# A change to a kernel

A Trainium2 kernel in Tile for eight cores. Each change is traced through the code before it is run; then its result is given, and at the end why.

## The inputs

From the reference program:

~~~python
D_MODEL = 1024
BATCH = 1
SEQ = 4096
DEPTH = 1
HEAD_DIM = 64
MIX_WIDTH = D_MODEL
ATTN_WIDTH = MIX_WIDTH // 2
ATTN_Q_HEADS = ATTN_WIDTH // HEAD_DIM
ATTN_KV_HEADS = 2
KV_WIDTH = ATTN_KV_HEADS * HEAD_DIM
WINDOW = 128
ATTN_BLOCK = 128
RWKV_WIDTH = MIX_WIDTH // 4
RWKV_HEADS = RWKV_WIDTH // HEAD_DIM
DECAY_LORA = 64
ICLR_LORA = 64
RWKV_LN_EPS = 64e-5
GLA_VAL_WIDTH = MIX_WIDTH // 4
GLA_HEADS = 4
GLA_VAL_DIM = GLA_VAL_WIDTH // GLA_HEADS
GLA_KEY_WIDTH = GLA_VAL_WIDTH // 2
GLA_KEY_DIM = GLA_KEY_WIDTH // GLA_HEADS
GLA_GATE_LORA = 16
GLA_GATE_NORMALIZER = 16.0
GLA_CHUNK = 64
IN_SPLITS = (ATTN_WIDTH, KV_WIDTH, KV_WIDTH, ATTN_WIDTH,
             3 * RWKV_WIDTH, RWKV_WIDTH,
             GLA_KEY_WIDTH, GLA_KEY_WIDTH, GLA_VAL_WIDTH, GLA_VAL_WIDTH)
IN_WIDTH = 2 * ATTN_WIDTH + 2 * KV_WIDTH + 4 * RWKV_WIDTH + 2 * GLA_KEY_WIDTH + 2 * GLA_VAL_WIDTH
NORM_EPS = 1e-6
kernel_name = "hybrid_swa_rwkv7_gla_parallel_heads"
~~~

The reference program's inputs, by name, type and shape, before any split over the cores:

~~~text
x: bfloat16 [1, 4096, 1024]
c: bfloat16 [1, 1024]
ada_w: bfloat16 [1, 1024, 3072]
ada_b: bfloat16 [1, 3072]
norm_pre: bfloat16 [1, 1024]
norm_post: bfloat16 [1, 1024]
w_in: bfloat16 [1, 1024, 3072]
w_out: bfloat16 [1, 1024, 1024]
attn_sinks: bfloat16 [1, 8]
rwkv_mu_rkv: bfloat16 [1, 768]
rwkv_mu_w: bfloat16 [1, 1024]
rwkv_mu_a: bfloat16 [1, 1024]
rwkv_w0: bfloat16 [1, 256]
rwkv_w1: bfloat16 [1, 1024, 64]
rwkv_w2: bfloat16 [1, 64, 256]
rwkv_a0: bfloat16 [1, 256]
rwkv_a1: bfloat16 [1, 1024, 64]
rwkv_a2: bfloat16 [1, 64, 256]
rwkv_k_k: bfloat16 [1, 256]
rwkv_k_a: bfloat16 [1, 256]
rwkv_r_k: bfloat16 [1, 4, 64]
rwkv_ln_w: bfloat16 [1, 256]
rwkv_ln_b: bfloat16 [1, 256]
gla_gk1: bfloat16 [1, 1024, 16]
gla_gk2: bfloat16 [1, 16, 128]
gla_gk_b: bfloat16 [1, 128]
gla_norm_w: bfloat16 [1, 64]
~~~

## The kernel

This version passes the check below. Parts that the changes do not touch are left out, as marked.

~~~python
import numpy as np
import ml_dtypes
from concourse import mybir, bass
from concourse.libnrt import (
    PhysicalAddress,
    get_dma_mask_from_physical,
    logical_to_physical_core_id,
)
BF = mybir.dt.bfloat16
F32 = mybir.dt.float32
U16 = mybir.dt.uint16
A = mybir.AluOpType
# ... lines 13 to 19 left out
def _constants():
    t = np.arange(128)
    ident = np.eye(128)
    blk = (t[:, None] // 64 == t[None, :] // 64).astype(np.float64)
    center = ident - blk / 64.0
# ... lines 25 to 28 left out
    strict = (t64 < s64).astype(np.float64)
    ident2 = (t64 == s64).astype(np.float64)
    gram = np.concatenate([strict_t, incl_t] * 4, axis=1)
# ... lines 32 to 34 left out
    parts = dict(
        ident=ident,
        blk=blk,
        mean_blk=blk / 64.0,
        center=center,
        gram=gram,
        strict=strict,
        ident2=ident2,
# ... lines 43 to 79 left out
def kernel(tc, ins, outs, dbg=None):
# ... lines 81 to 92 left out
    V, S, P, PE = nc.vector, nc.scalar, nc.gpsimd, nc.tensor
    with (
        tc.sbuf_pool(name="wts", bufs=1) as wp,
        tc.sbuf_pool(name="act", bufs=1) as ap,
        tc.sbuf_pool(name="wk", bufs=2) as wk,
# ... lines 98 to 114 stand in the diff
        rows_a = sb([19, 128], BF, "rows_a")
        S.dma_start(out=rows_a[0:8, :], in_=ins["c"][0].rearrange("(r p) -> r p", p=128))
        S.dma_start(out=rows_a[8:16, :], in_=ins["norm_pre"][0].rearrange("(r p) -> r p", p=128))
        S.dma_start(out=rows_a[16:19, :], in_=ins["ada_b"][0].rearrange("(r p) -> r p", p=128))
        cst = sb([128, cst_np.shape[1]], BF, "cst")
        def C(name):
            o, n = offs[name]
            return cst[:, o : o + n]
# ... lines 123 to 125 left out
        for lo, hi in ((1280, 2048), (2304, 2816), (0, 768), (2048, 2304), (2816, 3072), (768, 1280)):
            W[lo, hi] = arena[:, apos : apos + 8 * (hi - lo)].rearrange("p (k n) -> p k n", k=8)
            apos += 8 * (hi - lo)
        def win(k, col, n):
            for (lo, hi), t in W.items():
                if lo <= col and col + n <= hi:
                    return t[:, k, col - lo : col - lo + n]
# ... lines 133 to 135 left out
        TK = w_out_f[:, 0:4096].rearrange("p (a i n) -> p a i n", a=2, i=4)
        X = w_out_f[:, 4096:6144].rearrange("p (a i e n) -> p a i e n", a=2, i=4, e=2)
        GS = arena[:, 24576:28672].rearrange("p (a i n) -> p a i n", a=2, i=4)
# ... lines 139 to 160 left out
        def load_rows(t, base, names, eng):
            pos = 0
            for nm, n in names:
                src = ins[nm][0]
                if nm == "rwkv_r_k":
                    src = src.rearrange("h d -> (h d)")
# ... lines 167 to 171 left out
                else:
                    eng.dma_start(out=t[pos : pos + n, :], in_=src.rearrange("(r p) -> r p", p=128))
# ... lines 174 to 177 left out
        def load_w(lo, hi, eng):
            for (a, b), t in W.items():
                if a <= lo and hi <= b:
                    return eng.dma_start(out=t[:, :, lo - a : hi - a], in_=w_src[:, :, lo:hi])
# ... lines 182 to 187 left out
        Z = sb([128, 2, 8, 4, 64], BF, "Z")
        P.memset(Z[:], 0.0)
        epl = sb([128, 2, 8, 65], BF, "epl")
        P.memset(epl[:, :, :, 0:1], 1.0)
        DBp = sb([128, 2, 8, 128], BF, "DBp")
        P.memset(DBp[:], 0.0)
# ... lines 194 to 196 left out
        P.memset(Mbd[:], 0.0)
        SinBD = sb([128, 2, 128], BF, "SinBD")
        P.memset(SinBD[:], 0.0)
        SgBD = sb([128, 256], BF, "SgBD")
# ... lines 201 to 207 stand in the diff
        ce = sb([128, 8], F32, "ce")
        S.activation(ce[:], pva[:, 0:8], AF.Exp, scale=-1.0)
        V.tensor_scalar_add(ce[:], ce[:], 1.0)
# ... lines 211 to 217 stand in the diff
        ada_mine = sb([128, 3], F32, "ada_mine")
        mine_inst = V.tensor_add(ada_mine[:], ps[:, 0:3], pva[:, 16:19])
        ada_all = sb([128, 8, 3], F32, "ada_all")
        Q = nc.sync
# ... lines 222 to 241 left out
        load(out=w2a[0:64, 0, :], in_=ins["rwkv_w2"][0])
        load(out=w2a[64:128, 1, :], in_=ins["rwkv_a2"][0])
        for lo, hi in ((1280, 1536), (1792, 2048), (2304, 2816), (2048, 2304), (2816, 3072), (768, 1280), (0, 768)):
            after(load_w(lo, hi, Q), gate_dma)
# ... lines 246 to 252 stand in the diff
        def par(nm, j=0):
            o, n = rb[nm]
            return pvb[:, o + j : o + j + 1]
        def parn(nm):
            o, n = rb[nm]
            return pvb[:, o : o + n]
        for u, nm in enumerate(("rwkv_mu_w", "rwkv_mu_a")):
            o, n = rb[nm]
            sl = slice(64 * u, 64 * u + 64)
            V.tensor_tensor(lora_s[:, :, sl], lora1[:, :, sl], pvb[:, o : o + n].unsqueeze(2).to_broadcast([128, 8, 64]), A.mult)
# ... lines 263 to 269 left out
        V.scalar_tensor_tensor(mod[:], ada[:, 8:16], 1.0, pva[:, 8:16], A.add, A.mult)
# ... lines 271 to 275 left out
        for lo, hi in ((0, 2), (2, 5)):
            for i in range(lo, hi):
                src = xt[:, i, :] if i < 4 else xh
                if i % 2 == 0:
                    S.activation(xn[:, i, :], src, AF.Square, accum_out=ssx[:, i : i + 1])
                else:
                    after(V.tensor_tensor_reduce(xn[:, i, :], src, src, 1.0, 0.0, A.mult, A.add, ssx[:, i : i + 1]), mine_inst)
            S.activation(rsx[:, lo:hi], ssx[:, lo:hi], AF.Ln, scale=1.0 / 1024, bias=eps6[:])
            S.activation(rsx[:, lo:hi], rsx[:, lo:hi], AF.Exp, scale=-0.5)
# ... lines 285 to 292 stand in the diff
            if k % 2 == 0:
                V.tensor_scalar(hT[:, k, :], ps[:, 0:640], mod[:, k : k + 1], ada[:, k : k + 1], A.mult, A.add)
# ... lines 295 to 301 stand in the diff
        V.tensor_scalar(omu[:], parn("rwkv_mu_rkv"), -1.0, 1.0, A.mult, A.add)
        hw0 = sb([128, 4], F32, "hw0")
        V.tensor_scalar_mul(hw0[:, 0:2], parn("rwkv_w0"), 0.5)
        V.tensor_scalar_mul(hw0[:, 2:4], parn("rwkv_a0"), 0.5)
# ... lines 306 to 311 left out
        V.tensor_scalar(hka[:, 2:4], parn("rwkv_k_a"), -0.5, 1.0, A.mult, A.add)
# ... lines 313 to 318 left out
        def project(col, n=128, rhs_lo=128, rhs_n=512):
            ps = bank("pA")
# ... lines 321 to 326 left out
            t = S.activation(o, i_, AF.Tanh, **kw)
            for l_ in lastnle:
                after(t, l_)
            tanhs.append(t)
# ... lines 331 to 337 stand in the diff
            mu = par("rwkv_mu_rkv", j)
            S.activation(t1[:, 2:514], ps[:], AF.Copy, scale=mu)
            S.activation(t1[:, 1:2], hp[:, 0:1], AF.Copy, scale=mu)
            V.scalar_tensor_tensor(o, ps[:], omu[:, j : j + 1], t1[:, 1:513], A.mult, A.add)
# ... lines 342 to 351 left out
        alpha = []
        def key(p):
            kraw.append(shift_mix(2 + p, rrk[:, 2 + p, :]))
            V.tensor_scalar_mul(blk2[:, p, :], C("blk"), kk2[:, p : p + 1])
# ... lines 356 to 362 stand in the diff
            if p == 1:
                after(l_, reload)
            rn = wk.tile([128, 512], F32, name="rn", tag="fB")
            e_ = S.activation(rn[:], ssk[:], AF.Exp, scale=-0.5, bias=b15[:, 0:1])
# ... lines 367 to 369 left out
            V.scalar_tensor_tensor(al[:], rn[:], 1e12, kraw[p], A.min, A.mult)
            alpha.append(al)
        key(0)
        ps = bank("pA")
# ... lines 374 to 377 left out
        lmid = sb([128, 512], BF, "lmid")
        S.copy(lmid[64:128, :], ps[64:128, :])
        tanh(lmid[0:64, :], ps[0:64, :])
        tha2 = sb([128, 2, 512], BF, "tha2")
        Dall = sb([128, 2, 8], F32, "Dall")
        hs = -0.5 * float(np.exp(-0.5))
        rr, vv, rt, at, bt, kt, bonus = [], [], [], [], [], [], []
        def project_rv(p):
            rv.append((shift_mix(0 + p, rrk[:, p, :]), shift_mix(4 + p, sb([128, 512], BF, f"vv{p}")[:])))
        rv = []
        lws = []
        for p in range(2):
            ps = bank("pB")
            PE.matmul(ps[:], w2a[:, 0, 128 * p : 128 * p + 128], lmid[:], start=True, stop=True)
            lw = wk.tile([128, 512], F32, name="lw", tag="fA")
            tanh(lw[:], ps[:], scale=0.5, bias=hw0[:, p : p + 1])
            V.tensor_scalar(lw[:], lw[:], hs, hs, A.mult, A.add)
            lws.append(lw)
            ps = bank("pB")
            PE.matmul(ps[:], w2a[:, 1, 128 * p : 128 * p + 128], lmid[:], start=True, stop=True)
            tanh(tha2[:, p, :], ps[:], scale=0.5, bias=hw0[:, 2 + p : 3 + p])
# ... lines 399 to 401 left out
        def prepare(p):
            lw = lws[p]
            bcum = wk.tile([128, 512], F32, name="bcum", tag="fB")
            V.tensor_tensor_scan(bcum[:], C("reset"), lw[:], 0.0, A.mult, A.add)
# ... lines 406 to 408 left out
            after(S.activation(em[:], bcum[:], AF.Exp, scale=-1.0), reload)
            after(S.activation(Dall[:, p, :], b3[:, :, 63], AF.Exp), reload)
            th = tha2[:, p, :]
            r0, v_ = rv[p]
            def chunks(ap_):
                return ap_.rearrange("p (c t) -> p c t", t=64)
            a_ = sb([128, 512], BF, f"at{p}")
            V.scalar_tensor_tensor(chunks(a_[:]), chunks(alpha[p][:]), nkk[:, p : p + 1], epl[:, p, :, 0:64], A.mult, A.mult)
            r_ = sb([128, 512], BF, f"rt{p}")
            V.tensor_mul(chunks(r_[:]), chunks(r0), epl[:, p, :, 1:65])
            for e in range(2):
                sl = slice(64 * e, 64 * e + 64)
                P.tensor_copy(Z[sl, p, :, 2 * e, :], chunks(a_[sl, :]))
                P.tensor_copy(Z[sl, p, :, 2 * e + 1, :], chunks(r_[sl, :]))
            am = wk.tile([128, 512], BF, name="am", tag="bB", bufs=3)
            V.tensor_scalar(am[:], th, hkk[:, p : p + 1], hkk[:, p : p + 1], A.mult, A.add)
            V.tensor_mul(am[:], am[:], alpha[p][:])
            b_ = sb([128, 512], BF, f"bt{p}")
            V.tensor_mul(b_[:], am[:], em[:])
            km = wk.tile([128, 512], BF, name="km", tag="bC", bufs=3)
            V.tensor_scalar(km[:], th, hka[:, p : p + 1], hka[:, 2 + p : 3 + p], A.mult, A.add)
            V.tensor_mul(km[:], km[:], kraw[p])
            k_ = sb([128, 512], BF, f"kt{p}")
            V.tensor_mul(k_[:], km[:], em[:])
            rkk = wk.tile([128, 512], BF, name="rkk", tag="rkk")
            P.tensor_tensor(rkk[:], r0, km[:], A.mult)
            rr.append(r0)
            vv.append(v_)
            rt.append(r_)
            at.append(a_)
            bt.append(b_)
# ... lines 440 to 446 stand in the diff
            bonus.append(bo)
# ... lines 448 to 545 stand in the diff
        def scan(p, tag):
            V.tensor_copy(Pst[:, p, 0, 0:64], C("ident2"))
            for ch in range(8):
                ps = tag()
                for e in range(2):
                    es = slice(64 * e, 64 * e + 64)
                    PE.matmul(ps[es, 0:128], MT[es, p, ch, :], Pst[es, p, ch, :], start=True, stop=True)
                V.scalar_tensor_tensor(Pst[:, p, ch + 1, :], ps[:, 0:128], Dall[:, p, ch : ch + 1], DBp[:, p, ch, :], A.mult, A.add)
            for e in range(2):
                es = slice(64 * e, 64 * e + 64)
                V.tensor_copy(Mbd[es, p, es], Pst[es, p, 8, 0:64])
            ps = tag()
# ... lines 558 to 570 stand in the diff
        gab = wk.tile([128, 512], F32, name="gab", tag="fA")
        S.activation(gab[:], gnz[:], AF.Abs)
        S.activation(gab[:], gab[:], AF.Exp, scale=-1.0)
        gla_ln = S.activation(gab[:], gab[:], AF.Ln, bias=1.0)
        after(gla_ln, reload)
        V.scalar_tensor_tensor(gnz[:], gnz[:], 0.0, gab[:], A.max, A.add)
        ps = project(2304)
        gq = sb([128, 512], BF, "gq")
        S.activation(gq[:], ps[:], AF.Copy, scale=float(32.0**-0.5))
        ps_k = project(2432)
        gkt = sb([128, 512], BF, "gkt")
        S.copy(gkt[:], ps_k[:])
        Vg = sb([128, 4, 256], BF, "Vg")
        for i in range(4):
            ps = bank("pA")
            for k in range(8):
                PE.matmul(ps[:, 0:256], hT[:, k, 128 + 128 * i : 256 + 128 * i], win(k, 2560, 256), start=k == 0, stop=k == 7)
            S.copy(Vg[:, i, :], ps[:, 0:256])
        gb = sb([128, 512], F32, "gb")
        V.tensor_scalar_mul(gnz[:], gnz[:], -1.0 / 16.0)
        V.tensor_tensor_scan(gb[:], ones_c[:, 0:1].to_broadcast([128, 512]), gnz[:], 0.0, A.mult, A.add)
        P.memset(Zq, 0.0)
        gb4 = gb[:].rearrange("p (i t) -> p i t", t=128)
        gd = wk.tile([128, 512], F32, name="gd", tag="fB")[:].rearrange("p (i t) -> p i t", t=128)
        V.tensor_tensor(gd, gb4, gb4[:, :, 63:64].to_broadcast([128, 4, 128]), A.subtract)
        V.tensor_scalar(gd, gd, 80.0, -80.0, A.min, A.max)
        gep = wk.tile([128, 512], BF, name="gep", tag="bC", bufs=3)
        gem = wk.tile([128, 512], BF, name="gem", tag="bB", bufs=3)
        gef = sb([128, 512], BF, "gef")
# ... lines 600 to 607 left out
        gexp.append(S.activation(gem[:], gd.rearrange("p i t -> p (i t)"), AF.Exp, scale=-1.0))
        gexp.append(S.activation(gef[:], gb[:], AF.Exp))
        V.tensor_mul(gkt[:], gkt[:], gem[:])
        for h in range(4):
            hs_ = slice(32 * h, 32 * h + 32)
            eng = V if h % 2 == 0 else P
            eng.tensor_mul(Zq[hs_, :, h, :], gq[hs_, :].rearrange("p (i t) -> p i t", t=128), gep[hs_, :].rearrange("p (i t) -> p i t", t=128))
# ... lines 615 to 628 stand in the diff
            P.tensor_tensor(Gat[:, i, :].rearrange("p (h t) -> p h t", h=4), graw[:].rearrange("p (h t) -> p h t", h=4), C("causal_t").unsqueeze(1).to_broadcast([128, 4, 128]), A.mult)
# ... lines 630 to 636 stand in the diff
            if i == 0:
                V.tensor_scalar_mul(Rf[:], ps[:, 0:64], nxt)
            else:
                V.tensor_tensor(Rf[:], ps[:, 0:64], Rf[:], A.add)
                V.tensor_scalar_mul(Rf[:], Rf[:], nxt)
            V.tensor_copy(Rst[:, i + 1, :], Rf[:])
        V.tensor_copy(xchg[0][:, 192:256], Rf[:])
        V.tensor_copy(xchg[0][:, 256:257], gde[:, 5:6])
# ... lines 645 to 651 stand in the diff
                    o = ps[64 * e : 64 * e + 64, 128 * i : 128 * i + 128]
                    PE.matmul(o, Vg[:, i, 64 * h : 64 * h + 64], Gat[:, i, 128 * h : 128 * h + 128], start=True, stop=i == 0)
                    if i > 0:
                        PE.matmul(o, Rst[:, i, :], Zq[:, i, h, :], start=False, stop=True)
            S.copy(Gloc[:, u, :], ps[:])
# ... lines 657 to 659 left out
        ]
        def exchange(p):
            with tc.collective(replica_groups=GROUPS, shared_outs=[xa[p]], sems=1) as cc:
# ... lines 663 to 674 stand in the diff
                    cs = slice(64 * ch, 64 * ch + 64)
                    PE.matmul(gp[es, cs], Pst[es, p, ch, 0:64], QT[es, p, ch, :], start=True, stop=True)
                    PE.matmul(yp[es, cs], Pst[es, p, ch, 64:128], QT[es, p, ch, :], start=True, stop=True)
            g_ = sb([128, 512], BF, f"GT{p}")
            S.copy(g_[:], gp[:])
            y_ = sb([128, 512], BF, f"Yloc{p}")
            V.tensor_tensor(y_[:], yp[:], Yl[:, p, :, :].rearrange("p c t -> p (c t)"), A.add)
# ... lines 682 to 686 left out
        for lo, n in ((0, 128), (128, 512)):
            ps = project(512, 128, lo, n)
            for g in range(2):
                S.copy(k_aug[0:64, g, lo : lo + n], ps[64 * g : 64 * g + 64, 0:n])
        Va = sb([128, 5, 128], BF, "Va")
        for i in range(5):
            ps = bank("pA")
            for k in range(8):
                PE.matmul(ps[:, 0:128], hT[:, k, 128 * i : 128 * i + 128], win(k, 640, 128), start=k == 0, stop=k == 7)
            S.copy(Va[:, i, :], ps[:, 0:128])
        def q_proj(g):
            ps = project(128 * g)
            for e in range(2):
                S.activation(q_aug[0:64, 2 * g + e, :], ps[64 * e : 64 * e + 64, :], AF.Copy, scale=0.125)
# ... lines 701 to 706 left out
        V.tensor_copy(sk[0:8, :], C("ident")[0:8, 0:8])
        V.tensor_tensor(sk[0:8, :], sk[0:8, :], pvb[0:8, o : o + 1].to_broadcast([8, 8]), A.mult)
        ps = bank("pA")
# ... lines 710 to 712 left out
        exps = []
        table = [reload]
        def texp(*a_, **k_):
# ... lines 716 to 724 stand in the diff
                PE.matmul(prv[:, hs_], lq, k_aug[:, g, 128 * i : 128 * i + 128], start=True, stop=True)
                PE.matmul(cur[:, hs_], lq, k_aug[:, g, 128 * i + 128 : 128 * i + 256], start=True, stop=True)
            V.copy_predicated(cur[:].rearrange("p (h t) -> p h t", h=4), prevm[:].unsqueeze(1).to_broadcast([128, 4, 128]), prv[:].rearrange("p (h t) -> p h t", h=4))
            nm = wk.tile([128, 4], F32, name="nm", tag="nm")
            V.tensor_reduce(nm[:], cur[:].rearrange("p (h t) -> p h t", h=4), AX.X, A.max)
            skg = sinks[:, 4 * g : 4 * g + 4]
            V.tensor_tensor(nm[:], nm[:], skg, A.max)
            es_ = wk.tile([128, 4], F32, name="es", tag="es")
            V.tensor_tensor(es_[:], skg, nm[:], A.subtract)
            V.tensor_scalar_mul(nm[:], nm[:], -1.0)
            texp(es_[:], es_[:], AF.Exp)
            rs = wk.tile([128, 4], F32, name="rs", tag="rs")
            Pm = wk.tile([128, 512], BF, name="Pm", tag="bA", bufs=3)[:].rearrange("p (h t) -> p h t", h=4)
            for h4 in range(4):
                hs_ = slice(128 * h4, 128 * h4 + 128)
                texp(Pm[:, h4, :], cur[:, hs_], AF.Exp, bias=nm[:, h4 : h4 + 1], accum_out=rs[:, h4 : h4 + 1])
# ... lines 741 to 747 stand in the diff
                PE.matmul(pt[:, hs_], Pm[:, h4, :], dg[:, h4, :], start=True, stop=True)
            PT = wk.tile([128, 4, 128], BF, name="PT", tag="PT")
            S.copy(PT[:].rearrange("p h t -> p (h t)"), pt[:])
            PTc = wk.tile([128, 512], BF, name="PTc", tag="bB", bufs=3)[:].rearrange("p (h t) -> p h t", h=4)
# ... lines 752 to 758 stand in the diff
                PE.matmul(o, Va[:, i, 64 * g : 64 * g + 64], PTp[:, e::2, :], start=False, stop=True)
            S.copy(att[:, 2 * g : 2 * g + 2, 128 * i : 128 * i + 128], op[:, 0:256].rearrange("p (u t) -> p u t", u=2))
        Sg = sb([128, 64], F32, "Sg")
        Sga = sb([128, 64], F32, "Sga")
        gDr = sb([128, 8], F32, "gDr")
        def fold_gla():
# ... lines 765 to 767 left out
            for j in range(1, 7):
                V.scalar_tensor_tensor(Sg[:], Sg[:], gDr[:, j : j + 1], xa[0][:, j, 192:256], A.mult, A.add)
                V.scalar_tensor_tensor(Sga[:], Sg[:], tab[:, j + 1 : j + 2], Sga[:], A.mult, A.add)
            for h in range(4):
                hs_ = slice(32 * h, 32 * h + 32)
                V.tensor_copy(SgBD[hs_, 64 * h : 64 * h + 64], Sga[hs_, :])
        def fold_rwkv(p):
# ... lines 775 to 777 left out
            for j in range(1, 7):
                ps = bank("pB")
                PE.matmul(ps[:, 0:64], xa[p][:, j, 0:128], H, start=True, stop=True)
                Hn = sb([128, 64], BF, f"H{p}_{j}")
                V.tensor_tensor(Hn[:], ps[:, 0:64], xa[p][:, j, 128:192], A.add)
                H = Hn[:]
                V.scalar_tensor_tensor(Sacc[:], H, tab[:, j + 1 : j + 2], Sacc[:], A.mult, A.add)
            for e in range(2):
                es = slice(64 * e, 64 * e + 64)
                V.tensor_copy(SinBD[es, p, es], Sacc[es, :])
        epsr = sb([128, 1], F32, "epsr")
        V.memset(epsr[:], 64e-5)
# ... lines 790 to 797 stand in the diff
            else:
                PE.matmul(yp[:], SgBD[:, 128 * (u - 2) : 128 * (u - 2) + 128], qg[:], start=True, stop=False)
# ... lines 800 to 806 stand in the diff
            texp(lr[:], lr[:], AF.Exp, scale=-0.5)
            V.tensor_tensor(un[:, u, :], lr[:], yp[:], A.mult)
        sga = sb([128, 4, 512], BF, "sga")
        sgr = sb([128, 2, 512], BF, "sgr")
        sgg = sb([128, 2, 512], BF, "sgg")
        def gate(col, o):
            ps = project(col)
            S.copy(o, ps[:])
        def silu_gates():
# ... lines 816 to 819 left out
                for e_ in exps:
                    after(a_, e_)
                silus.append(a_)
# ... lines 823 to 849 stand in the diff
        gg_hi = sb([128, 8], BF, "gg_hi")
        gg_lo = sb([128, 8], BF, "gg_lo")
        V.tensor_copy(gg_hi[:], gg[:])
        V.tensor_sub(gg_lo[:], gg[:], gg_hi[:])
        gg_row = sb([128, 1024], BF, "gg_row")
        for hf in range(2):
            ps = bank("pA")
            for k in range(4):
                kk = 4 * hf + k
                PE.matmul(ps[:, 128 * k : 128 * k + 128], gg_hi[:, kk : kk + 1].to_broadcast([128, 128]), C("ident"), start=True, stop=False)
                PE.matmul(ps[:, 128 * k : 128 * k + 128], gg_lo[:, kk : kk + 1].to_broadcast([128, 128]), C("ident"), start=False, stop=True)
            S.copy(gg_row[:, 512 * hf : 512 * hf + 512], ps[:])
        for u in range(4):
            V.tensor_mul(att[:, u, :], att[:, u, :], sga[:, u, :])
        for p in range(2):
            V.scalar_tensor_tensor(un[:, 2 + p, :], un[:, 2 + p, :], hln[:, 4:5], sgg[:, p, :], A.mult, A.mult)
            V.tensor_scalar(un[:, p, :], un[:, p, :], hln[:, p : p + 1], hln[:, 2 + p : 3 + p], A.mult, A.add)
            V.tensor_add(un[:, p, :], un[:, p, :], bonus[p][:])
            V.tensor_mul(un[:, p, :], un[:, p, :], sgr[:, p, :])
# ... lines 869 to 880 stand in the diff
                S.activation(jk[:], ps[:], AF.Square, accum_out=s2[:, hf : hf + 1])
                yps.append(ps)
            s1 = wk.tile([128, 1], F32, name="s1", tag="s1")
            V.tensor_tensor(s1[:], s2[:, 0:1], s2[:, 1:2], A.add)
            texp(s1[:], s1[:], AF.Ln, scale=1.0 / 1024, bias=eps6[:])
            texp(s1[:], s1[:], AF.Exp, scale=-0.5)
            for hf in range(2):
                fs = slice(512 * hf, 512 * hf + 512)
                o1 = wk.tile([128, 512], BF, name="o1", tag="bC", bufs=3)
# ... lines 890 to 899 stand in the diff
        with tc.collective(replica_groups=GROUPS, shared_outs=recv, sems=4) as cc:
            for arm in tc.SwitchCoreId([mybir.EngineType.Pool], n=256):
                r = arm.logical % 8
# ... lines 903 to 918 left out
~~~

## The check

Each version is built for the chip and then run in the instruction-level simulator with its race detector on. The run must end, and the outputs must be finite and agree with the reference within bounds. A version can fail by a data race, a semaphore race, a deadlock, NaN or inf, wrong values, a read of memory that it has not written, or a refusal by the build. The simulator fills memory that was never written with NaN and refuses most reads of bytes that still belong to an earlier tile. Tile gives a tile its slot at its first write; tiles of one tag take their slots in the order in which the code first writes them, while other ready work may be reordered; a deadlock over slots is found when the kernel is built. The race detector takes semaphore waits and drains, with what follows from them, as order. Queue order serves between TensorE's matmuls and transposes, except in the row-tile case below; on another engine it does not order a compute instruction's write after an earlier compute instruction's read, whatever the distance. It also counts as data races, when nothing orders them, two engines on one PSUM bank and 32-partition quadrant, reads included; two matmuls from different row tiles of one tiling mode into one bank and quadrant; and two Pool instructions in which different Q7 cores both read or both write the same 16 partitions, the cores being counted from each operand's start partition. A wait on an engine's compute instruction covers its earlier compute instructions. Most reads of SBUF or PSUM bytes last written under another tensor's name are refused, padding included.

## Change 1, to the kernel above

~~~diff
--- before.py
+++ after.py
@@ -98,17 +98,29 @@
         tc.psum_pool(name="gr", bufs=1) as gr,
     ):
         S.preload_act_table_set("natural_log_exp_and_others")
+        rot = [0]
         def bank(tag):
-            return gr.tile([128, 512], F32, name=tag, tag=tag, bufs=2 if tag[0] == "p" else 1)
-        rot = [0]
-        def lane():
-            rot[0] = (rot[0] + 1) % 4
-            return bank(f"l{rot[0]}")
+            if tag == "pB":
+                rot[0] ^= 1
+                tag = f"t{rot[0]}"
+            if tag == "g":
+                rot[0] ^= 1
+                if rot[0]:
+                    return wide(0)[:, 0:512]
+                tag = "t0"
+            return gr.tile([128, 512], F32, name=tag, tag=tag, bufs=2 if tag == "pA" else 1)
+        def wide(p):
+            return gr.tile([128, 1024], F32, name=f"w{p}", tag=f"w{p}", bufs=1)
+        def pair(p):
+            if p == 2:
+                return bank("t0"), bank("t1")
+            w_ = wide(p)
+            return w_[:, 0:512], w_[:, 512:1024]
         def after(later, earlier):
             tc.add_manual_dep(later.ins, earlier.ins.name, mybir.DependencyInfo(mybir.DependencyClass.NoSync, mybir.DependencyReason.DATA), reason="table order")
         share = {
             "sga": "DBp", "att": "Pst", "un": "rrk", "sgr": "tha2", "sgg": "MT",
-            "gkt": "lmid", "GT0": "at0", "GT1": "at1", "Yloc0": "kt0", "Yloc1": "kt1",
+            "gkt": "lmid", "gg_row": "gnz", "gef": "eminus0", "ktok": "eminus1", "GT0": "at0", "GT1": "at1", "Yloc0": "kt0", "Yloc1": "kt1",
         }
         def sb(shape, dt, name, pool=ap):
             return pool.tile(shape, dt, name=name, tag=share.get(name, name))
@@ -201,7 +213,7 @@
         P.memset(SgBD[:], 0.0)
         ones_c = sb([128, 128], BF, "ones_c")
         V.memset(ones_c[:], 1.0)
-        ps = lane()[:].bitcast(BF)
+        ps = bank("pB")[:].bitcast(BF)
         PE.transpose(ps[:, 0:19], rows_a[:], C("ident")[0:19, 0:19])
         pva = sb([128, 19], F32, "pva")
         V.tensor_copy(pva[:], ps[:, 0:19])
@@ -211,7 +223,7 @@
         V.reciprocal(ce[:], ce[:])
         csl = sb([128, 8], BF, "csl")
         V.tensor_mul(csl[:], ce[:], pva[:, 0:8])
-        ps = lane()
+        ps = bank("pB")
         for m in range(3):
             for k in range(8):
                 PE.matmul(ps[:, m : m + 1], ada_w[:, k, 128 * m : 128 * m + 128], csl[:, k : k + 1], start=k == 0, stop=k == 7)
@@ -246,7 +258,7 @@
         for g in range(2):
             load(out=k_aug[64:69, g, :], in_=kal_d[bass.ds(pid, 1), :, :].rearrange("a r n -> (a r) n"))
         load(out=prevm[:], in_=prev_d[:, :])
-        ps = lane()[:].bitcast(BF)
+        ps = bank("pB")[:].bitcast(BF)
         PE.transpose(ps[:, 0:NR1], rows_b[:], C("ident")[0:NR1, 0:NR1])
         pvb = sb([128, NR1 + NR2], F32, "pvb")
         V.tensor_copy(pvb[:, 0:NR1], ps[:, 0:NR1])
@@ -285,8 +297,9 @@
             for i in range(lo, hi):
                 src = xt[:, i, :] if i < 4 else xh
                 V.tensor_scalar_mul(xn[:, i, :], src, rsx[:, i : i + 1])
+        tbanks = [bank("pA"), bank("pA"), bank("pB"), bank("pB"), *pair(0), *pair(1)]
         for k in range(8):
-            ps = (bank(("pA", "pB")[k // 2 % 2]) if k < 4 else bank(f"l{k - 4}"))[:].bitcast(BF)
+            ps = tbanks[k][:, :].bitcast(BF)
             for i in range(5):
                 o = 0 if i == 4 else 128 + 128 * i
                 PE.transpose(ps[:, o : o + 128], xn[:, i, 128 * k : 128 * k + 128], C("ident"))
@@ -295,7 +308,7 @@
             else:
                 S.activation(hT[:, k, :], ps[:, 0:640], AF.Identity, scale=mod[:, k : k + 1], bias=ada[:, k : k + 1])
         V.tensor_scalar_mul(hT[:, :, 127:128], hT[:, :, 127:128], tab[:, 0:1])
-        ps = lane()[:].bitcast(BF)
+        ps = bank("pB")[:].bitcast(BF)
         PE.transpose(ps[:, 0:NR2], rows_c[:], C("ident")[0:NR2, 0:NR2])
         V.tensor_copy(pvb[:, NR1 : NR1 + NR2], ps[:, 0:NR2])
         omu = sb([128, 6], F32, "omu")
@@ -331,7 +344,7 @@
         def shift_mix(j, o):
             col = 1280 + 128 * j
             ps = project(col)
-            hp = bank("pB")
+            hp = bank("pA")
             for k in range(8):
                 PE.matmul(hp[:, 0:1], win(k, col, 128), hT[:, k, 127:128], start=k == 0, stop=k == 7)
             t1 = wk.tile([128, 514], BF, name="t1", tag="t1")
@@ -356,7 +369,7 @@
             V.tensor_scalar_mul(hblk[:, p, :], C("blk"), par("rwkv_r_k", p))
             sq = wk.tile([128, 512], BF, name="sq", tag="bA", bufs=3)
             P.tensor_tensor(sq[:], kraw[p], kraw[p], A.mult)
-            ps = bank("pB")
+            ps = bank("pA")
             PE.matmul(ps[:], blk2[:, p, :], sq[:], start=True, stop=True)
             ssk = wk.tile([128, 512], F32, name="ssk", tag="fA")
             l_ = S.activation(ssk[:], ps[:], AF.Ln, scale=float(2.0**30), bias=b15[:, 1:2])
@@ -440,7 +453,7 @@
             kt.append(k_)
             return rkk
         def add_bonus(p, rkk):
-            ps = bank("pB")
+            ps = bank("pA")
             PE.matmul(ps[:], hblk[:, p, :], rkk[:], start=True, stop=True)
             bo = sb([128, 512], BF, f"bonus{p}")
             V.tensor_mul(bo[:], ps[:], vv[p])
@@ -448,98 +461,96 @@
         QT = sb([128, 2, 8, 64], BF, "QT")
         MT = sb([128, 2, 8, 64], BF, "MT")
         Yl = sb([128, 2, 8, 64], BF, "Yl")
-        def chunk_group(p, i):
-            tok = slice(128 * i, 128 * i + 128)
-            ps = bank(f"l{i}")
-            PE.matmul(ps[:, 0:128], vv[p][:, tok], C("center"), start=True, stop=True)
-            PE.matmul(ps[:, 128:256], bt[p][:, tok], C("ident"), start=True, stop=True)
-            PE.matmul(ps[:, 256:384], kt[p][:, tok], C("ident"), start=True, stop=True)
-            PE.matmul(ps[:, 384:512], at[p][:, tok], C("ident"), start=True, stop=True)
-            S.copy(TK[:, p, i, :], ps[:])
-            ps = bank(f"l{i}")
-            ps2 = bank(f"l{i}")
-            for c in range(2):
-                ch = 2 * i + c
-                tk = slice(128 * i + 64 * c, 128 * i + 64 * c + 64)
-                sl = slice(64 * c, 64 * c + 64)
-                zr = Z[:, p, ch, :, :].rearrange("p a t -> p (a t)")
-                PE.matmul(ps[sl, 0:256], bt[p][:, tk], zr, start=True, stop=True)
-                PE.matmul(ps[sl, 256:512], kt[p][:, tk], zr, start=True, stop=True)
+        def chunk_phase(p):
+            zr = Z[:, p].rearrange("p c a t -> p c (a t)")
+            for j in range(2):
+                ps = wide(p)
+                for i in range(2 * j, 2 * j + 2):
+                    tok = slice(128 * i, 128 * i + 128)
+                    o = 512 * (i - 2 * j)
+                    for n_, (src, m_) in enumerate(((vv[p], "center"), (bt[p], "ident"), (kt[p], "ident"), (at[p], "ident"))):
+                        PE.matmul(ps[:, o + 128 * n_ : o + 128 * n_ + 128], src[:, tok], C(m_), start=True, stop=True)
+                S.copy(TK[:, p, 2 * j : 2 * j + 2, :].rearrange("p i n -> p (i n)"), ps[:])
+            blocks = [(i, c, slice(64 * c, 64 * c + 64), slice(128 * i + 64 * c, 128 * i + 64 * c + 64)) for i in range(4) for c in range(2)]
+            UA = wk.tile([128, 4, 2, 2, 64], BF, name="UA", tag=f"UA{p}", bufs=1)
+            Tt = wk.tile([128, 4, 2, 64], BF, name="Tt", tag=f"Tt{p}", bufs=1)
+            AkV = wk.tile([128, 4, 2, 64], BF, name="AkV", tag=f"AkV{p}", bufs=1)
+            def tview(t):
+                return t[:].rearrange("p (i e t) -> p i e t", i=4, e=2)
+            ps2 = bank(f"t{p}")
+            for i, c, sl, tk in blocks:
                 for e in range(2):
-                    PE.matmul(ps2[sl, 64 * e : 64 * e + 64], Z[:, p, ch, 2 * e, :], bt[p][:, tk], start=True, stop=True)
-            V.tensor_mul(GS[:, p, i, :], ps[:], C("gram"))
-            G4 = GS[:, p, i, :].rearrange("p (m e x t) -> p m e x t", m=2, e=2, x=2)
-            UA = wk.tile([128, 2, 2, 64], BF, name="UA", tag=f"UA{i}")
-            Tt = wk.tile([128, 2, 64], BF, name="Tt", tag=f"Tt{i}")
-            V.tensor_tensor(UA[:, :, 1, :], ps2[:, 0:128].rearrange("p (e t) -> p e t", e=2), C("strict").unsqueeze(1).to_broadcast([128, 2, 64]), A.mult)
-            V.tensor_tensor(Tt[:], G4[:, 0, :, 0, :], C("ident2").unsqueeze(1).to_broadcast([128, 2, 64]), A.add)
-            for c in range(2):
-                sl = slice(64 * c, 64 * c + 64)
+                    PE.matmul(ps2[sl, 128 * i + 64 * e : 128 * i + 64 * e + 64], Z[:, p, 2 * i + c, 2 * e, :], bt[p][:, tk], start=True, stop=True)
+            V.tensor_tensor(UA[:, :, :, 1, :], tview(ps2), C("strict").unsqueeze(1).unsqueeze(1).to_broadcast([128, 4, 2, 64]), A.mult)
+            for j in range(2):
+                ps = wide(p)
+                for i, c, sl, tk in blocks[4 * j : 4 * j + 4]:
+                    o = 512 * (i - 2 * j)
+                    PE.matmul(ps[sl, o : o + 256], bt[p][:, tk], zr[:, 2 * i + c], start=True, stop=True)
+                    PE.matmul(ps[sl, o + 256 : o + 512], kt[p][:, tk], zr[:, 2 * i + c], start=True, stop=True)
+                V.tensor_tensor(GS[:, p, 2 * j : 2 * j + 2, :], ps[:].rearrange("p (i n) -> p i n", i=2), C("gram").unsqueeze(1).to_broadcast([128, 2, 512]), A.mult)
+            G4 = GS[:, p].rearrange("p i (m e x t) -> p i m e x t", m=2, e=2, x=2)
+            V.tensor_tensor(Tt[:], G4[:, :, 0, :, 0, :], C("ident2").unsqueeze(1).unsqueeze(1).to_broadcast([128, 4, 2, 64]), A.add)
+            ps2 = bank(f"t{p}")
+            for i, c, sl, tk in blocks:
                 for e in range(2):
-                    PE.matmul(ps2[sl, 128 + 64 * e : 192 + 64 * e], G4[sl, 1, e, 0, :], TK[sl, p, i, 64 * e : 64 * e + 64], start=True, stop=True)
-            AkV = wk.tile([128, 2, 64], BF, name="AkV", tag=f"AkV{i}", bufs=1)
-            V.tensor_copy(AkV[:], ps2[:, 128:256].rearrange("p (e t) -> p e t", e=2))
+                    PE.matmul(ps2[sl, 128 * i + 64 * e : 128 * i + 64 * e + 64], G4[sl, i, 1, e, 0, :], TK[sl, p, i, 64 * e : 64 * e + 64], start=True, stop=True)
+            V.tensor_copy(AkV[:], tview(ps2))
             for st in range(6):
-                np_ = bank(f"l{i}")
-                for c in range(2):
-                    sl = slice(64 * c, 64 * c + 64)
+                if st < 5:
+                    ua = wide(p)[:].rearrange("p (i e x t) -> p i e x t", i=4, e=2, x=2)
+                    for i, c, sl, tk in blocks:
+                        for e in range(2):
+                            U_ap = G4[sl, i, 0, e, 0, :] if st == 0 else UA[sl, i, e, 0, :]
+                            A_ap = UA[sl, i, e, 1, :]
+                            if st < 4:
+                                PE.matmul(ua[sl, i, e, 0, :], A_ap, U_ap, start=True, stop=True)
+                            PE.matmul(ua[sl, i, e, 1, :], U_ap, A_ap, start=True, stop=True)
+                if st > 0:
+                    tp = tview(bank(f"t{p}"))
+                    for i, c, sl, tk in blocks:
+                        for e in range(2):
+                            PE.matmul(tp[sl, i, e, :], UA[sl, i, e, 1, :], Tt[sl, i, e, :], start=True, stop=True)
+                if st < 5:
+                    lo = 0 if st < 4 else 1
+                    S.copy(UA[:, :, :, lo:2, :], ua[:, :, :, lo:2, :])
+                if st > 0:
+                    V.tensor_tensor(Tt[:], tp, Tt[:], A.add)
+            xp = wide(p)[:].rearrange("p (i e n) -> p i e n", i=4, e=2)
+            for i, c, sl, tk in blocks:
+                for e in range(2):
+                    PE.matmul(xp[sl, i, e, 0:64], Tt[sl, i, e, :], TK[sl, p, i, 384 + 64 * e : 448 + 64 * e], start=True, stop=True)
+                    PE.matmul(xp[sl, i, e, 64:128], Tt[sl, i, e, :], AkV[sl, i, e, :], start=True, stop=True)
+            S.copy(X[:, p], xp)
+            for j in range(2):
+                qp = wide(p)[:].rearrange("p (c n) -> p c n", c=4)
+                for i, c, sl, tk in blocks[4 * j : 4 * j + 4]:
+                    n_ = 2 * i + c - 4 * j
                     for e in range(2):
-                        U_ap = G4[sl, 0, e, 0, :] if st == 0 else UA[sl, e, 0, :]
-                        A_ap = UA[sl, e, 1, :]
-                        o = 192 * e
-                        if st < 4:
-                            PE.matmul(np_[sl, o : o + 64], A_ap, U_ap, start=True, stop=True)
-                        if st < 5:
-                            PE.matmul(np_[sl, o + 64 : o + 128], U_ap, A_ap, start=True, stop=True)
-                        if st > 0:
-                            PE.matmul(np_[sl, o + 128 : o + 192], A_ap, Tt[sl, e, :], start=True, stop=True)
-                n4 = np_[:, 0:384].rearrange("p (e x t) -> p e x t", e=2, x=3)
-                if st < 5:
-                    UA2 = wk.tile([128, 2, 2, 64], BF, name="UA", tag=f"UA{i}")
-                    lo = 0 if st < 4 else 1
-                    S.copy(UA2[:, :, lo:2, :], n4[:, :, lo:2, :])
-                if st > 0:
-                    Tt2 = wk.tile([128, 2, 64], BF, name="Tt", tag=f"Tt{i}")
-                    V.tensor_tensor(Tt2[:], n4[:, :, 2, :], Tt[:], A.add)
-                    Tt = Tt2
-                if st < 5:
-                    UA = UA2
-            xp = bank(f"l{i}")
-            for c in range(2):
-                sl = slice(64 * c, 64 * c + 64)
-                for e in range(2):
-                    PE.matmul(xp[sl, 128 * e : 128 * e + 64], Tt[sl, e, :], TK[sl, p, i, 384 + 64 * e : 448 + 64 * e], start=True, stop=True)
-                    PE.matmul(xp[sl, 128 * e + 64 : 128 * e + 128], Tt[sl, e, :], AkV[sl, e, :], start=True, stop=True)
-            S.copy(X[:, p, i, :, :], xp[:, 0:256].rearrange("p (e t) -> p e t", e=2))
-            for c in range(2):
-                ch = 2 * i + c
-                sl = slice(64 * c, 64 * c + 64)
-                qp = bank(f"l{i}")
-                for e in range(2):
-                    es = slice(64 * e, 64 * e + 64)
-                    W_ = X[sl, p, i, e, 0:64]
-                    Uv = X[sl, p, i, e, 64:128]
-                    Vt = TK[sl, p, i, 64 * e : 64 * e + 64]
-                    Bt = TK[sl, p, i, 128 + 64 * e : 192 + 64 * e]
-                    Kt = TK[sl, p, i, 256 + 64 * e : 320 + 64 * e]
-                    PE.matmul(qp[es, 0:64], W_, G4[sl, 0, e, 1, :], start=True, stop=True)
-                    PE.matmul(qp[es, 64:128], W_, Bt, start=True, stop=True)
-                    PE.matmul(qp[es, 128:192], Bt, Uv, start=True, stop=False)
-                    PE.matmul(qp[es, 128:192], Kt, Vt, start=False, stop=True)
-                    PE.matmul(qp[es, 192:256], Uv, G4[sl, 0, e, 1, :], start=True, stop=False)
-                    PE.matmul(qp[es, 192:256], Vt, G4[sl, 1, e, 1, :], start=False, stop=True)
-                V.tensor_tensor(QT[:, p, ch, :], qp[:, 0:64], rt[p][:, 64 * ch : 64 * ch + 64], A.add)
-                V.tensor_tensor(MT[:, p, ch, :], qp[:, 64:128], C("ident2"), A.add)
-                S.activation(DBp[:, p, ch, 64:128], qp[:, 128:192], AF.Copy, scale=Dall[:, p, ch : ch + 1])
-                S.copy(Yl[:, p, ch, :], qp[:, 192:256])
+                        es = slice(64 * e, 64 * e + 64)
+                        W_ = X[sl, p, i, e, 0:64]
+                        Uv = X[sl, p, i, e, 64:128]
+                        Vt = TK[sl, p, i, 64 * e : 64 * e + 64]
+                        Bt = TK[sl, p, i, 128 + 64 * e : 192 + 64 * e]
+                        Kt = TK[sl, p, i, 256 + 64 * e : 320 + 64 * e]
+                        PE.matmul(qp[es, n_, 0:64], W_, G4[sl, i, 0, e, 1, :], start=True, stop=True)
+                        PE.matmul(qp[es, n_, 64:128], W_, Bt, start=True, stop=True)
+                        PE.matmul(qp[es, n_, 128:192], Bt, Uv, start=True, stop=False)
+                        PE.matmul(qp[es, n_, 128:192], Kt, Vt, start=False, stop=True)
+                        PE.matmul(qp[es, n_, 192:256], Uv, G4[sl, i, 0, e, 1, :], start=True, stop=False)
+                        PE.matmul(qp[es, n_, 192:256], Vt, G4[sl, i, 1, e, 1, :], start=False, stop=True)
+                cs = slice(4 * j, 4 * j + 4)
+                V.tensor_tensor(MT[:, p, cs, :], qp[:, :, 64:128], C("ident2").unsqueeze(1).to_broadcast([128, 4, 64]), A.add)
+                V.tensor_tensor(DBp[:, p, cs, 64:128], qp[:, :, 128:192], Dall[:, p, cs].unsqueeze(2).to_broadcast([128, 4, 64]), A.mult)
+                V.tensor_tensor(QT[:, p, cs, :], qp[:, :, 0:64], rt[p][:, 256 * j : 256 * j + 256].rearrange("p (c t) -> p c t", c=4), A.add)
+                S.copy(Yl[:, p, cs, :], qp[:, :, 192:256])
         rkks = []
         for p in range(2):
             if p == 1:
                 key(1)
             project_rv(p)
             rkks.append(prepare(p))
-            for i in range(4):
-                chunk_group(p, i)
+            chunk_phase(p)
         for p in range(2):
             add_bonus(p, rkks[p])
         xchg = [sb([128, 258], BF, "xchg0"), sb([128, 192], BF, "xchg1")]
@@ -558,13 +569,13 @@
             PE.matmul(ps[:, 0:128], Mbd[:, p, :], C("ident"), start=True, stop=True)
             V.tensor_copy(xchg[p][:, 0:128], ps[:, 0:128])
             V.tensor_copy(xchg[p][:, 128:192], Pst[:, p, 8, 64:128])
-        scan(0, lambda: bank("pB"))
+        scan(0, lambda: wide(0))
         ps = bank("pA")
         for k in range(8):
             PE.matmul(ps[0:16, :], gk1[:, k, :], hT[:, k, 128:640], start=k == 0, stop=k == 7)
         gkm = xall_f[0:16, 3072:3584]
         S.copy(gkm, ps[0:16, :])
-        ps = bank("pB")
+        ps = bank("g")
         PE.matmul(ps[:], gk2[:], gkm, start=True, stop=True)
         gnz = sb([128, 512], F32, "gnz")
         V.tensor_scalar(gnz[:], ps[:], -1.0, ngkb[:], A.mult, A.add)
@@ -615,14 +626,14 @@
         qg = sb([128, 512], BF, "qg")
         V.tensor_mul(qg[:], gq[:], gef[:])
         ktok = sb([128, 4, 128], BF, "ktok")
-        ps_t = bank("pB")
+        ps_t = bank("g")
         for i in range(4):
             tok = slice(128 * i, 128 * i + 128)
             PE.matmul(ps_t[:, tok], gkt[:, tok], C("ident"), start=True, stop=True)
         S.copy(ktok[:].rearrange("p i t -> p (i t)"), ps_t[:])
         for i in range(4):
             tok = slice(128 * i, 128 * i + 128)
-            ps = bank("pB")
+            ps = bank("g")
             PE.matmul(ps[:], gkt[:, tok], Zq[:, i, :, :].rearrange("p h t -> p (h t)"), start=True, stop=True)
             graw = wk.tile([128, 512], BF, name="graw", tag="bA", bufs=3)
             S.copy(graw[:], ps[:])
@@ -630,7 +641,7 @@
         Rst = sb([128, 5, 64], BF, "Rst")
         Rf = sb([128, 64], F32, "Rf")
         for i in range(4):
-            ps = bank("pB")
+            ps = bank("g")
             for h in range(4):
                 PE.matmul(ps[32 * h : 32 * h + 32, 0:64], ktok[:, i, 32 * h : 32 * h + 32], Vg[:, i, 64 * h : 64 * h + 64], start=True, stop=True, tile_position=(0, 32 * h))
             nxt = gde[:, i + 1 : i + 2]
@@ -645,7 +656,7 @@
         V.memset(xchg[0][:, 257:258], 0.0)
         Gloc = arena[:, 28672:29696].rearrange("p (u n) -> p u n", u=2)
         for u in range(2):
-            ps = bank("pB")
+            ps = bank("g")
             for i in range(4):
                 for e in range(2):
                     h = 2 * u + e
@@ -663,12 +674,11 @@
                 inc = cc.remote_dma_broadcast_einops(xa[p], xchg[p][:], remote_sem=cc.sems[0], repeat="R p f -> S p R f")
                 cc.wait_inc(cc.sems[0], inc, acquire=[xa[p]])
         exchange(0)
-        scan(1, lane)
+        scan(1, lambda: wide(1))
         exchange(1)
         GT, Yloc = [], []
         for p in range(2):
-            gp = bank("l2")
-            yp = bank("l3")
+            gp, yp = pair(p)
             for ch in range(8):
                 for e in range(2):
                     es = slice(64 * e, 64 * e + 64)
@@ -716,9 +726,8 @@
             t = S.activation(*a_, **k_)
             after(t, table[0])
             exps.append(t)
-        def attend(i, g, ba, bb):
-            cur = bank(ba)
-            prv = bank(bb)
+        def attend(i, g, pr):
+            cur, prv = pair(pr)
             for h4 in range(4):
                 lq = q_aug[:, 4 * g + h4, 128 * i : 128 * i + 128]
                 hs_ = slice(128 * h4, 128 * h4 + 128)
@@ -741,7 +750,7 @@
             V.tensor_tensor(rs[:], rs[:], es_[:], A.add)
             V.reciprocal(rs[:], rs[:])
             dg = wk.tile([128, 512], BF, name="dg", tag="bC", bufs=3)[:].rearrange("p (h t) -> p h t", h=4)
-            pt = bank(bb)
+            pt = prv
             for h4 in range(4):
                 hs_ = slice(128 * h4, 128 * h4 + 128)
                 V.tensor_scalar_mul(dg[:, h4, :], C("ident"), rs[:, h4 : h4 + 1])
@@ -752,7 +761,7 @@
             PTp = wk.tile([128, 4, 128], BF, name="PTp", tag="rkk")
             V.tensor_tensor(PTc, PT[:], C("causal_t").unsqueeze(1).to_broadcast([128, 4, 128]), A.mult)
             P.tensor_tensor(PTp[:], PT[:], C("anti_t").unsqueeze(1).to_broadcast([128, 4, 128]), A.mult)
-            op = bank(ba)
+            op = cur
             for e in range(2):
                 o = op[64 * e : 64 * e + 64, 0:256]
                 PE.matmul(o, Va[:, i + 1, 64 * g : 64 * g + 64], PTc[:, e::2, :], start=True, stop=False)
@@ -790,8 +799,8 @@
         epsg = sb([128, 1], F32, "epsg")
         V.memset(epsg[:], 1e-5)
         un = sb([128, 4, 512], BF, "un")
-        def head_norm(u, ba, bb):
-            yp = bank(ba)
+        def head_norm(u, pr):
+            yp, mp = pair(pr)
             if u < 2:
                 PE.matmul(yp[:], SinBD[:, u, :], GT[u][:], start=True, stop=False)
                 PE.matmul(yp[:], C("ident"), Yloc[u][:], start=False, stop=True)
@@ -800,7 +809,6 @@
                 PE.matmul(yp[:], C("ident"), Gloc[:, u - 2, :], start=False, stop=True)
             ysq = wk.tile([128, 512], BF, name="ysq", tag="t1")
             S.activation(ysq[:], yp[:], AF.Square)
-            mp = bank(bb)
             PE.matmul(mp[:], C("mean_blk"), ysq[:], start=True, stop=True)
             lr = wk.tile([128, 512], F32, name="lr", tag="fB")
             texp(lr[:], mp[:], AF.Ln, bias=epsr[:] if u < 2 else epsg[:])
@@ -823,27 +831,27 @@
             table[0] = S.preload_act_table_set("natural_log_exp_and_others")
             for a_ in silus:
                 after(table[0], a_)
-        b0, b1, b2 = ("pB", "pB"), ("l0", "l1"), ("l2", "l3")
-        attend(0, 0, *b0)
-        attend(0, 1, *b1)
-        attend(1, 0, *b2)
-        attend(1, 1, *b0)
-        attend(2, 0, *b1)
-        attend(2, 1, *b2)
+        b0, b1, b2 = 2, 0, 1
+        attend(0, 0, b0)
+        attend(0, 1, b1)
+        attend(1, 0, b2)
+        attend(1, 1, b0)
+        attend(2, 0, b1)
+        attend(2, 1, b2)
         fold_gla()
         fold_rwkv(0)
         fold_rwkv(1)
-        attend(3, 0, *b1)
-        attend(3, 1, *b2)
+        attend(3, 0, b1)
+        attend(3, 1, b2)
         for u in range(4):
             gate(768 + 128 * u, sga[:, u, :])
         for p in range(2):
             gate(2048 + 128 * p, sgr[:, p, :])
             gate(2816 + 128 * p, sgg[:, p, :])
-        head_norm(2, *b0)
-        head_norm(3, *b1)
-        head_norm(0, *b2)
-        head_norm(1, *b0)
+        head_norm(2, b0)
+        head_norm(3, b1)
+        head_norm(0, b2)
+        head_norm(1, b0)
         silu_gates()
         gg = sb([128, 8], F32, "gg")
         V.tensor_mul(gg[:], ada[:, 16:24], parn("norm_post"))
@@ -869,12 +877,13 @@
         xr = Z[:].rearrange("p a c z t -> p (a c z t)").rearrange("p (i d) -> p i d", i=4)
         nc.sync.dma_start(out=xr, in_=x[0, bass.ds(pid * 512, 512), :].rearrange("(i p) d -> p i d", p=128))
         ot = xr
-        def finish(i, banks):
+        def finish(i, pr):
+            banks = pair(pr)
             tok = slice(128 * i, 128 * i + 128)
             yps = []
             s2 = wk.tile([128, 2], F32, name="s2", tag="s2")
             for hf in range(2):
-                ps = bank(banks[hf])
+                ps = banks[hf]
                 for k in range(8):
                     PE.matmul(ps[:], att[:, k, tok] if k < 4 else un[:, k - 4, tok], w_out[:, k, 512 * hf : 512 * hf + 512], start=k == 0, stop=k == 7)
                 jk = wk.tile([128, 512], BF, name="jk", tag="bA", bufs=3)
@@ -890,10 +899,10 @@
                 S.activation(o1[:], yps[hf][:], AF.Copy, scale=s1[:])
                 V.tensor_mul(o1[:], o1[:], gg_row[:, fs])
                 V.tensor_add(ot[:, i, fs], o1[:], xr[:, i, fs])
-        finish(0, ("pB", "pB"))
-        finish(1, ("l0", "l1"))
-        finish(2, ("pB", "pB"))
-        finish(3, ("l2", "l3"))
+        finish(0, 2)
+        finish(1, 0)
+        finish(2, 1)
+        finish(3, 2)
         tc.no_sync_barrier()
         recv = [arena[:, 7168 * i : 7168 * i + 7168].rearrange("p (r d) -> p r d", r=7) for i in range(4)]
         out_v = out[0].rearrange("(r i p) d -> i p r d", r=8, p=128)
~~~

### Trace

1. Hunks, in order.
 - Pool helpers: tags `l0`–`l3` and `pB` go; `t0`, `t1`, `w0`, `w1` come. `pA` keeps two buffers. `rot` alternates `t0`/`t1` for "pB", and `wide(0)`/`t0` for "g". `share` gains `gg_row`→`gnz`, `gef`→`eminus0`, `ktok`→`eminus1`.
 - Four `lane()` calls become `bank("pB")` (rows_a, ada, rows_b, rows_c).
 - hT transposes: `tbanks`, eight bank views made up front.
 - `shift_mix`, `key`, `add_bonus`: "pB" becomes "pA".
 - `chunk_group(p, i)` becomes `chunk_phase(p)`: all four i at once, with `UA{p}`, `Tt{p}`, `AkV{p}` at one buffer, in `wide(p)` and `t{p}`.
 - `scan`: `wide(0)`, `wide(1)`. GLA: `bank("g")`. `gp, yp = pair(p)`.
 - `attend`: `pair(pr)`, `pt = prv`, `op = cur`. `head_norm` and `finish`: `pair(pr)`.

2. PSUM space. `pA` 2 banks, `t0` 1, `t1` 1, `w0` [128,1024] F32 = 4096 B = 2 banks, `w1` 2. The sum is 8 of 8, which fits.

3. SBUF. Before, UA took 4 tags × 2 × 512 B = 4096 B; after, 2 × 2048 B = 4096 B. Tt is 2048 B both times. AkV goes from 4 × 256 = 1024 B to 2 × 1024 = 2048 B, so +1024 B. `gg_row` (2048 B) moves onto `gnz` (512 × 4 = 2048 B), and `gef` and `ktok` (1024 B each) lose their own slots. Net use shrinks, provided the unseen eminus tiles are at least 1024 B.

4. Can the shared tags wedge? `gnz` is last read by the scan into `gb`, long before `gg_row`. The definitions of `eminus0`/`eminus1` are left out; in the print, `em` is used inside `prepare`, which precedes `gef` and `ktok`, and its readers `b_` and `k_` do not depend on either. No cycle shows.

5. `tbanks`: is a slot held too early? A slot is taken at first write, and views 0–3 are pA, pA, then two "pB" calls, whose toggles give both t banks. k=4,5 take the halves of `w0`, k=6,7 those of `w1`. Bitcast to BF, each half is 1024 wide, and 640 are used. k=4 is read by V and k=5 by S, in separate banks of one tile. Nothing waits in a ring.

6. `shift_mix` holds `ps` and `hp`, both pA, two slots. Both are read by the activations into `t1` and by the `scalar_tensor_tensor`, and are then free. `key` and `add_bonus` take one each. This closes on the two buffers.

7. `chunk_phase`, first stage. j=0: i=0 at columns 0–511, i=1 at 512–1023, each 128-column matmul inside one bank; K is the full 128. `S.copy` reads all 1024 columns after them. j=1 waits for the single `w{p}` slot. Shapes: TK slice [128,2,512] flattened = 1024. Good.

8. `ps2` strict part: lhsT `Z[:, p, ...]` uses 128 rows and the output is at `sl`. Over i=0..3, c, e every column of 0–511 is filled in both partition halves, so V reads only written data. The gram part: `bt[p][:, tk]`, K=128, 64 output partitions, columns o to o+511. `C("gram")` is 4 × 128 = 512 wide, broadcast over 2. Consistent.

9. AkV: `PE.matmul(ps2[sl, ...], G4[sl, i, 1, e, 0, :], TK[sl, ...])`. Here the contraction rows are `sl`, so the row tile depends on c: rows 0–63 for c=0, 64–127 for c=1. Do two row tiles meet in a bank and quadrant? The output is also at `sl`, so c=0 writes quadrants 0–1 and c=1 quadrants 2–3. They are disjoint.

10. The st loop. st=0: U from G4, A from `UA[...,1]`, both products into `ua`, copied over UA with lo=0. st=1: reads of UA for `ua` and `tp` precede the in-place `S.copy`, and Tile orders that write after the reads. st=4: only x=1 is written and only lo=1 copied. st=5: only `tp`. All outputs are at `sl` with operands at `sl`, so row tile c stays in its own quadrants. Nothing unwritten is read.

11. `xp`: `Tt[sl,...]` against `TK[sl,...]`, output at `sl`. Same result as step 9.

12. `qp`: output partitions are now `es`, chosen by e, while contraction rows are `sl`, chosen by c. `qp = wide(p)[:].rearrange("p (c n) -> p c n", c=4)` gives 256 fp32 = 1024 B per n_. So n_=0 and n_=1 lie in the first bank, n_=2 and n_=3 in the second. j=0, i=0, c=0: n_=0, lhsT `X[0:64, p, 0, e, 0:64]`. For e=0 the output is partitions 0–63, columns 0–255, bank 0. Then i=0, c=1: n_=1, lhsT `X[64:128, p, 0, e, 0:64]`; for e=0 the output is again partitions 0–63, columns 256–511, bank 0. Different row tiles, rows 0 and 64, both 64×64, write the same bank and the same quadrants 0 and 1. e=1 does likewise on quadrants 2 and 3.

13. Does anything order these? Between them stand only the c=0, e=1 matmuls on the same queue. Both chunks belong to one `wide(p)` tile, so no slot release falls between; the first reader, `V.tensor_tensor(MT[:, p, cs, :], ...)`, comes after the whole j group. In the removed code `qp = bank(f"l{i}")` stood inside the c loop with one buffer, so c=1 waited until the V and S readers of c=0 were done; that wait is gone with the block. The Trainium skill, on the PSUM page, says row tiles cannot access one bank at the same time, that software has to synchronise them, and that such writes raise the collision error or give wrong sums. Tile gives two TensorE instructions queue order only, which does not cover row tiles. The check counts exactly this as a data race. The middle trip i=1 (n_=2, 3, bank 1) and the last, j=1, i=3 (n_=2, 3), repeat it for both p. This suspicion stands.

14. `has_written` on the same tile: each start=True clears the bank's bits in its quadrants, and the accumulating pairs (`Bt, Uv` then `Kt, Vt`) are adjacent, with no other start between. In program order the sums hold, so the fault is the missing order and not the arithmetic as written.

15. Evacuations of `qp`: V writes MT, DBp and QT, S writes Yl, each reading both banks. Tile serialises two engines on a bank of one tile. DBp by V replaces a ScalarE copy; `Dall[:, p, cs]` unsqueezed and broadcast to [128,4,64] matches, with one tensor input in PSUM.

16. `scan`: lhsT `MT[es]`, output `ps[es]`; row tile and quadrants move together. The same holds for `gp`, `yp` with `Pst[es]`. `bank("g")` users: the `ktok` matmuls have K=128 with a column position; the others also contract full height in the print. No row clash.

17. `attend`: `pt = prv` rewrites `prv` after `copy_predicated` has read it; `op = cur` rewrites `cur` after the four `texp` reads. Both are accesses within one tile, which Tile tracks. `head_norm` and `finish`: each pair is released after its last reader, and pairs 2, 0, 1, 2 create no cycle.

18. Build legality. `Tt` from `G4[:, :, 0, :, 0, :]` keeps three free dims (steps 512, 128, 1), which cannot merge; the others merge or keep three as well. A three-free-dim `tensor_tensor` operand is of a kind with the printed rearranged `prevm`/`cur` operands plus one dim; no printed rule refuses it, though this is less sure than step 13.

19. Weighing. Slots, space, values and written bytes hold as far as the lines show. The qp stage puts row tiles 0 and 64 into one bank and quadrant with no wait on any schedule, twice per p. The forecast is a data race at the `qp` matmuls, a small chance remaining for a build refusal first.

Verdict before the run: it fails with a data race (chance of passing: 6 in 100).

### Result

The version failed with a data race.

~~~text
concourse.bass_interp.WorkerRaceCondition: Worker process crashed during simulation: 1 (exit code 1), 2 (exit code 1), 3 (exit code 1), 4 (exit code 1), 5 (exit code 1), 6 (exit code 1), 7 (exit code 1), 8 (exit code 1)
Worker 1 raised bass_rust.PsumBankConflict: PSUM bank conflict (core 0): PE WRITE(w0_843) and the earlier PE WRITE(w0_843) both use PSUM bank 4, partitions 0-31, and nothing orders them: the earlier instruction is PE instruction #1118 and engine PE is only synchronized with PE instructions through #1084. PSUM collision: two Tensor Engine matmuls from different row tiles (stationary operands at SBUF partitions 0 and 64, tiling mode 64x64) write the same PSUM bank quadrant (partitions 0-63 and 0-63) without ordering. The PE array runs different row tiles of one tiling mode concurrently; on trn2  [cut]
Prior Instruction I-849 :  PE Matmult out=[dt.float32@w0_843_set+192:[[1024, 64], [1, 64]]] in=[dt.bfloat16@arena_114_set+24896:[[29696, 64], [1, 64]], dt.bfloat16@w_out_115_set:[[8192, 64], [1, 64]]] start_tensor_calc=False stop_tensor_calc=True tile_size=(64, 64) tile_position=(0, 0) ldweights=False  layer=timed_kernel
Current Instruction I-856 :  PE Matmult out=[dt.float32@w0_843_set+256:[[1024, 64], [1, 64]]] in=[dt.bfloat16@arena_114_set+1925184:[[29696, 64], [1, 64]], dt.bfloat16@w_out_115_set+528384:[[8192, 64], [1, 64]]] start_tensor_calc=True stop_tensor_calc=True tile_size=(64, 64) tile_position=(64, 0) ldweights=False  layer=timed_kernel
Prior Instruction Traceback:
File "kernel.py", line 553, in kernel
chunk_phase(p)
File "kernel.py", line 541, in chunk_phase
PE.matmul(qp[es, n_, 192:256], Vt, G4[sl, i, 1, e, 1, :], start=False, stop=True)
~~~

## Trying a fix

Steps 12 and 13 found this. In the message, the prior write at `w0_843` column 192 is n_=0 from partition 0; the current write at column 256 is n_=1 from partition 64. Each row tile c needs its own bank of `wide(p)`, with the readers restoring chunk order.

~~~diff
--- before.py
+++ after.py
@@ -524,7 +524,7 @@
             S.copy(X[:, p], xp)
             for j in range(2):
-                qp = wide(p)[:].rearrange("p (c n) -> p c n", c=4)
+                qp = wide(p)[:].rearrange("p (c i n) -> p i c n", c=2, i=2)
                 for i, c, sl, tk in blocks[4 * j : 4 * j + 4]:
-                    n_ = 2 * i + c - 4 * j
+                    n_ = i - 2 * j
                     for e in range(2):
                         es = slice(64 * e, 64 * e + 64)
@@ -534,15 +534,15 @@
                         Bt = TK[sl, p, i, 128 + 64 * e : 192 + 64 * e]
                         Kt = TK[sl, p, i, 256 + 64 * e : 320 + 64 * e]
-                        PE.matmul(qp[es, n_, 0:64], W_, G4[sl, i, 0, e, 1, :], start=True, stop=True)
-                        PE.matmul(qp[es, n_, 64:128], W_, Bt, start=True, stop=True)
-                        PE.matmul(qp[es, n_, 128:192], Bt, Uv, start=True, stop=False)
-                        PE.matmul(qp[es, n_, 128:192], Kt, Vt, start=False, stop=True)
-                        PE.matmul(qp[es, n_, 192:256], Uv, G4[sl, i, 0, e, 1, :], start=True, stop=False)
-                        PE.matmul(qp[es, n_, 192:256], Vt, G4[sl, i, 1, e, 1, :], start=False, stop=True)
+                        PE.matmul(qp[es, n_, c, 0:64], W_, G4[sl, i, 0, e, 1, :], start=True, stop=True)
+                        PE.matmul(qp[es, n_, c, 64:128], W_, Bt, start=True, stop=True)
+                        PE.matmul(qp[es, n_, c, 128:192], Bt, Uv, start=True, stop=False)
+                        PE.matmul(qp[es, n_, c, 128:192], Kt, Vt, start=False, stop=True)
+                        PE.matmul(qp[es, n_, c, 192:256], Uv, G4[sl, i, 0, e, 1, :], start=True, stop=False)
+                        PE.matmul(qp[es, n_, c, 192:256], Vt, G4[sl, i, 1, e, 1, :], start=False, stop=True)
                 cs = slice(4 * j, 4 * j + 4)
-                V.tensor_tensor(MT[:, p, cs, :], qp[:, :, 64:128], C("ident2").unsqueeze(1).to_broadcast([128, 4, 64]), A.add)
-                V.tensor_tensor(DBp[:, p, cs, 64:128], qp[:, :, 128:192], Dall[:, p, cs].unsqueeze(2).to_broadcast([128, 4, 64]), A.mult)
-                V.tensor_tensor(QT[:, p, cs, :], qp[:, :, 0:64], rt[p][:, 256 * j : 256 * j + 256].rearrange("p (c t) -> p c t", c=4), A.add)
-                S.copy(Yl[:, p, cs, :], qp[:, :, 192:256])
+                V.tensor_tensor(MT[:, p, cs, :].rearrange("p (i c) t -> p i c t", c=2), qp[:, :, :, 64:128], C("ident2").unsqueeze(1).unsqueeze(1).to_broadcast([128, 2, 2, 64]), A.add)
+                V.tensor_tensor(DBp[:, p, cs, 64:128].rearrange("p (i c) t -> p i c t", c=2), qp[:, :, :, 128:192], Dall[:, p, cs].rearrange("p (i c) -> p i c", c=2).unsqueeze(3).to_broadcast([128, 2, 2, 64]), A.mult)
+                V.tensor_tensor(QT[:, p, cs, :].rearrange("p (i c) t -> p i c t", c=2), qp[:, :, :, 0:64], rt[p][:, 256 * j : 256 * j + 256].rearrange("p (i c t) -> p i c t", i=2, c=2), A.add)
+                S.copy(Yl[:, p, cs, :].rearrange("p (i c) t -> p i c t", c=2), qp[:, :, :, 192:256])
         rkks = []
         for p in range(2):
~~~

Row tile 0 now writes only columns 0 to 511 and row tile 64 only 512 to 1023, so no bank takes both; the j groups remain separated by the tile's readers. PSUM stays at 8 banks. Each reader permutes two pairs back into chunk order with three free dimensions, the count `Tt` already builds with. Left-out lines or a hidden later fault in the GLA or attention pairs remain the smaller risk. Chance of passing: 83 in 100.

The patched version passed the check.

The pass confirms that one row tile per bank removes the race and that the permuted readers restore chunk order; the patched version was not run on a chip. The patch cures the fault without adding a wait. It keeps the change whole: one `wide(p)` tile per j and one read per output, at the price of a third free dimension in each reader. No other printed place shows the same slip.

## Why change 1 failed

The case turns on a PSUM rule that the Trainium skill gives on its PSUM page: software must order two row tiles of one tiling mode that write one bank and quadrant, since queue order does not. Before the change, the one-buffer tag taken inside the c loop supplied that order through the slot wait.

On a chip, not run: the PSUM page measured error 1004 for row tiles colliding at four or more columns, and these write 64. Overlap at a distance of seven instructions is not measured.

The trace in hindsight. Steps 12 and 13 decided it.

Three side statements are false. Step 6, "Both are read by the activations into `t1` and by the `scalar_tensor_tensor`": that instruction reads `ps` and `t1`, never `hp`. Step 16, "the others also contract full height": `PE.matmul(ps[:], gk2[:], gkm)` contracts 16 rows, `gkm` being `xall_f[0:16, 3072:3584]`. Step 19, "twice per p": each i pairs its two row tiles in one bank, so four times per p, in both partition halves.

Step 4 rested partly on left-out `eminus` definitions, and step 18 guessed at operand legality. The failing version built, which settles space, slot cycles and that legality. The patched version passed, so the first fault hid no second one that the check can find.

To carry over. When per-chunk PSUM tiles are merged into one wide tile, list for each bank and quadrant the row tiles (stationary start partitions) that write it: the slot wait that separated them goes with the old tile, and TensorE queue order does not replace it.
